# A change to a kernel

A Trainium2 kernel in Tile for eight cores. Each change is traced through the code before it is run; then its result is given, and at the end why.

## The inputs

From the reference program:

~~~python
D_MODEL = 1024
BATCH = 1
SEQ = 1024
DEPTH = 2
GRID_W = 64
CTX_LEN = 256
N_MIXERS = 4
ATT_HEADS = 8
ATT_DK = 64
ATT_DV = 2 * ATT_DK
ATT_QK_WIDTH = ATT_HEADS * 2 * ATT_DK
ATT_WIDTH = ATT_HEADS * ATT_DV
Q_BLOCK = 128
ROPE_BASE = 10000.0
CONF_WIDTH = D_MODEL
CONF_KW = 31
SC_WIDTH = D_MODEL
SC_KW = 3
POOL_WIDTH = D_MODEL
POOL_WINDOWS = (2, 4, 8, 16)
POOL_GROUP = POOL_WIDTH // len(POOL_WINDOWS)
DEEPNORM_ALPHA = (2 * DEPTH) ** 0.25
DEEPNORM_BETA = (8 * DEPTH) ** -0.25
LN_EPS = 1e-5
kernel_name = "hybrid_interleaved_diffusion_block"
_drawn_inputs = setup_float32
def setup_float32(seed: int = 0) -> dict:
    key = jax.random.key(0)
    ks = iter(jax.random.split(key, 64))
    nrm = lambda shape, s: jax.random.normal(next(ks), shape, jnp.float32) * s
    nA, nB, nC, nD = (_layers_of_kind(k) for k in range(N_MIXERS))
    D = D_MODEL
    return {
        "x": nrm((BATCH, SEQ, D), 1.0),
        "c": nrm((BATCH, D), 1.0),
        "ctx": nrm((BATCH, CTX_LEN, D), 1.0),
        "c_ctx": nrm((D,), 1.0),
        "mod_w": nrm((DEPTH, D, 3 * D), D ** -0.5),
        "mod_b": nrm((DEPTH, 3 * D), 0.02),
        "ln_g": 1.0 + nrm((DEPTH, D), 0.05),
        "ln_b": nrm((DEPTH, D), 0.02),
        "attn_w_in": nrm((nA, D, 2 * ATT_QK_WIDTH + 2 * ATT_WIDTH), D ** -0.5),
        "attn_w_out": nrm((nA, ATT_WIDTH, D), ATT_WIDTH ** -0.5 * DEEPNORM_BETA),
        "attn_lambda_q1": nrm((nA, ATT_DK), 0.1),
        "attn_lambda_k1": nrm((nA, ATT_DK), 0.1),
        "attn_lambda_q2": nrm((nA, ATT_DK), 0.1),
        "attn_lambda_k2": nrm((nA, ATT_DK), 0.1),
        "attn_subln_g": 1.0 + nrm((nA, ATT_DV), 0.05),
        "conf_w_in": nrm((nB, D, 3 * CONF_WIDTH), D ** -0.5),
        "conf_dw_w": nrm((nB, CONF_KW, CONF_WIDTH), CONF_KW ** -0.5),
        "conf_dw_b": nrm((nB, CONF_WIDTH), 0.02),
        "conf_ln_g": 1.0 + nrm((nB, CONF_WIDTH), 0.05),
        "conf_ln_b": nrm((nB, CONF_WIDTH), 0.02),
        "conf_w_out": nrm((nB, CONF_WIDTH, D), CONF_WIDTH ** -0.5 * DEEPNORM_BETA),
        "sc_w_in": nrm((nC, D, 4 * SC_WIDTH), D ** -0.5),
        "sc_conv_w": nrm((nC, SC_KW, SC_WIDTH), SC_KW ** -0.5),
        "sc_w_out": nrm((nC, SC_WIDTH, D), SC_WIDTH ** -0.5 * DEEPNORM_BETA),
        "pool_w_in": nrm((nD, D, 2 * POOL_WIDTH), D ** -0.5),
        "pool_w_group": nrm((nD, len(POOL_WINDOWS), POOL_GROUP, POOL_GROUP), POOL_GROUP ** -0.5),
        "pool_scale": 1.0 + nrm((nD, POOL_WIDTH), 0.1),
        "pool_w_out": nrm((nD, POOL_WIDTH, D), POOL_WIDTH ** -0.5 * DEEPNORM_BETA),
    }
def setup_float32(seed=0):
    import zlib
    import numpy as np
    out = dict(_drawn_inputs(seed))
    spreads = {}
    factors = {'mod_b': 5.643,
     'attn_lambda_q1': 200.0,
     'attn_lambda_q2': 45.952,
     'attn_lambda_k2': 23.464,
     'attn_subln_g': 8.0,
     'conf_dw_b': 8.0,
     'conf_ln_g': 8.0,
     'conf_ln_b': 29.984}
    for name, (base, spread) in spreads.items():
        noise = np.random.default_rng([zlib.crc32(name.encode()), seed]).standard_normal(out[name].shape)
        drawn = base * np.exp(spread * noise) if base else spread * noise
        out[name] = __import__('jax').numpy.asarray(drawn.astype(out[name].dtype))
    for name, factor in factors.items():
        out[name] = (out[name] * factor).astype(out[name].dtype)
    return out
def setup_inputs():
    return {k: jnp.asarray(v).astype(jnp.bfloat16) for k, v in setup_float32(0).items()}
~~~

## The kernel

This version passes the check below. Parts that the changes do not touch are left out, as marked.

~~~python
import math
import numpy as np
import ml_dtypes
import concourse.bass as bass
from concourse import mybir
from concourse.libnrt import logical_to_physical_core_id, get_dma_mask_from_physical
BF = mybir.dt.bfloat16
F32 = mybir.dt.float32
AF = mybir.ActivationFunctionType
OP = mybir.AluOpType
AX = mybir.AxisListType
G = [list(range(8))]
# ... lines 13 to 18 stand in the diff
        "ctx": (None, W8, None),
        "mod_w": (None, None, W8),
        "mod_b": (None, W8),
        "conf_dw_w": (None, None, W8),
        "conf_dw_b": (None, W8),
    }
def _consts():
    bf = ml_dtypes.bfloat16
# ... lines 27 to 31 left out
    cos = np.concatenate([np.cos(ang).T] * 2, 0)
    sin = np.concatenate([np.sin(ang).T] * 2, 0)
    rm = np.zeros((128, 128), np.float32)
# ... lines 35 to 47 left out
    cf = np.concatenate([np.eye(128), np.ones((128, 128))], 1).astype(np.float32)
    return cb, cf, cos.astype(bf), sin.astype(bf)
def kernel(tc, ins, outs):
    nc = tc.nc
    out = outs[0]
    pid = nc.partition_id()
    cbn, cfn, cosn, sinn = _consts()
    d_cb = nc.inline_tensor(cbn, "k_cb")
    d_cf = nc.inline_tensor(cfn, "k_cf")
    d_cos = nc.inline_tensor(cosn, "k_cos")
    d_sin = nc.inline_tensor(sinn, "k_sin")
    with tc.sbuf_pool(name="sb", bufs=1) as sb, tc.sbuf_pool(name="wk", bufs=2) as wk, \
            tc.psum_pool(name="ps", bufs=1) as pp, \
            tc.manual_schedule(engines={mybir.EngineType.PE, mybir.EngineType.DVE, mybir.EngineType.Activation}):
        def S(shape, dt, name, tag=None):
            return sb.tile(shape, dt, name=name, tag=tag or name)
        def big():
            return pp.tile([128, 1024], F32, name="big", tag="big", bufs=2)
        def av(name):
            return pp.tile([128, 512], F32, name=name, tag="av", bufs=3)
        pre = [True]
        def misc(shape, dt):
            if pre[0]:
                return pp.tile(shape, dt, name="avm", tag="av", bufs=3)
            return pp.tile(shape, dt, name="misc", tag="misc", bufs=1)
# ... lines 73 to 77 left out
        cf = S([128, 256], F32, "cf")
        warm = S([128, 512], BF, "warm")
# ... lines 80 to 91 left out
        def fill(n):
            fp_ = pp.tile([128, 512], F32, name="fill", tag="misc", bufs=1)
            for _ in range(n):
                nc.tensor.matmul(fp_[:], lhsT=warm[:, 0:128], rhs=warm[:], start=True, stop=True)
        fill(5)
        wi = ins["attn_w_in"][0].rearrange("(k p) n -> p k n", p=128)
        wvz = S([128, 8, 256], BF, "wvz")
        wa = [S([128, 8, 128], BF, f"wa{j}") for j in range(2)]
        ld(out=wa[0][:], in_=wi[:, :, bass.ds(pid * 128, 128)])
        ident = cb[:, 0:128]
        rm = cb[:, 128:256]
# ... lines 103 to 105 left out
        onesb = cb[:, 300:428]
        identf = cf[:, 0:128]
        onesf = cf[:, 128:256]
        mm = nc.tensor.matmul
        negh = S([128, 1], F32, "negh")
        nc.gpsimd.memset(negh[:], -0.5)
        def tr(o, i, idn):
            mm(o, lhsT=i, rhs=idn, start=True, stop=True, is_transpose=True)
# ... lines 114 to 130 left out
        xal = S([128, 4, 8, 2, 160], BF, "xal", "xal")
        xall = [xal[:, j] for j in range(4)]
        colev = []
# ... lines 134 to 148 left out
        mcr = [S([128, 24, 2], F32, f"modc{l}") for l in range(2)]
        with tc.collective(replica_groups=G, shared_outs=[xal[:], mcr[0][:]], sems=5) as cc:
            def agx(j):
                return cc.remote_dma_broadcast_einops(xall[j], xT[:, 2 * j:2 * j + 2, :], remote_sem=cc.sems[j],
                                                      repeat="R p k f -> S p R k f")
            n0 = agx(0)
            nr = cc.remote_dma_broadcast_einops(mcr[0][:].rearrange("p (r i) w -> p r (i w)", i=3), col0[:], remote_sem=cc.sems[4], repeat="R p f -> S p R f")
            cc.wait_inc(cc.sems[4], nr, acquire=[mcr[0][:]], block_collective=True)
            n1, n2, n3 = agx(1), agx(2), agx(3)
            fence0 = cc.wait_inc(cc.sems[0], n0, acquire=[xall[0]])
            cc.wait_inc(cc.sems[1], n1, acquire=[xall[1]])
            cc.wait_inc(cc.sems[2], n2, acquire=[xall[2]])
            fence1 = cc.wait_inc(cc.sems[3], n3, acquire=[xall[3]])
        def after(inst, fence):
            tc.add_manual_dep(inst.ins, fence.ins.name, mybir.DependencyInfo(mybir.DependencyClass.Sync, mybir.DependencyReason.DATA))
# ... lines 164 to 284 stand in the diff
            nc.vector.tensor_scalar_add(ve[:, 0:n], var, eps)
            nc.gpsimd.tensor_tensor(out=dst, in0=ve[:, 0:n], in1=negh[:].to_broadcast([128, n]), op=OP.pow)
        def prep_mod1():
            col1 = modcol(1, mw1)
# ... lines 289 to 319 stand in the diff
            nlam = S([128, 1], F32, "nlam")
            nc.vector.scalar_tensor_tensor(nlam[:], le[:, 1:2], -0.2, le[:, 0:1], op0=OP.add, op1=OP.subtract)
# ... lines 322 to 328 stand in the diff
            acol = S([128, 8], F32, "acol")
            bcol = S([128, 8], F32, "bcol")
            nc.vector.tensor_mul(acol[:], vcol[:, 16:24], mc1[:, 8:16, 0])
# ... lines 332 to 342 stand in the diff
            nc.vector.tensor_copy(wcol[:], wps[:])
            w4 = S([128, 32, 32], BF, "w4")
            nc.gpsimd.tensor_tensor(out=w4[:], in0=wcol[:].unsqueeze(2).to_broadcast([128, 32, 32]),
                                    in1=e4.unsqueeze(1).to_broadcast([128, 32, 32]), op=OP.mult)
            u4 = S([128, 4, 1056], BF, "u4", "mw")
            nc.gpsimd.memset(u4[:, :, 0:16], 0.0)
            nc.gpsimd.memset(u4[:, :, 1036:1056], 0.0)
            W["w4"], W["u4"] = w4, u4
        def gfold(l, key, ks):
# ... lines 352 to 469 stand in the diff
        fill(3)
        st0 = S([128, 2, 6], F32, "st0")
        for h in range(2):
            for k in range(8):
                mm(xps[h][:], lhsT=yA[:, k, :], rhs=wo[:, k, 512 * h:512 * h + 512], start=False, stop=(k == 7))
            nc.vector.bn_stats(st0[:, h, :], xps[h][:])
        fill(7)
        mv0 = S([128, 2], F32, "mv0")
        nc.vector.bn_aggr(mv0[:], st0[:])
# ... lines 479 to 492 left out
        for k in range(8):
            src = tps2[k % 2][:, 128 * (k // 2):128 * (k // 2) + 128]
# ... lines 495 to 502 left out
        nc.gpsimd.tensor_tensor(out=x1[:], in0=x1[:], in1=b0r[:], op=OP.add)
        uT = S([128, 8, 128], BF, "uT", "hx2")
        for j in range(2):
            ga = av("ga")
            gg = av("gg")
            for dst, base in ((gg, 1024), (ga, 0)):
                for i in range(4):
                    c0 = base + 128 * (4 * j + i)
                    for k in range(8):
                        mm(dst[:, 128 * i:128 * i + 128], lhsT=wc[k][:, c0:c0 + 128], rhs=h1[k][:], start=(k == 0), stop=(k == 7))
            th = wk.tile([128, 512], F32, name="thg", tag="th")
# ... lines 514 to 519 stand in the diff
                dst = u4[32 * s:32 * s + 32, :, 15 - s:15 - s + 1024].rearrange("c g (R f) -> c g R f", R=8)
                n += cc.remote_dma_broadcast_einops(dst, uT[:], remote_sem=cc.sems[0],
# ... lines 522 to 537 stand in the diff
            if h == 0:
                sq = S([128, 8, 128], BF, "sq", "hx6")
            for j in range(8):
                for g in range(4):
                    mm(cps[32 * g:32 * g + 32, :], lhsT=w4[:, 8 * g + j, :], rhs=u4[:, g, 512 * h + 4 * j:512 * h + 4 * j + 512],
                       start=(j == 0), stop=(j == 7), tile_position=(0, 32 * g), skip_group_check=True)
            hs = slice(4 * h, 4 * h + 4)
            nc.scalar.activation(cv[:, hs, :].rearrange("p a b -> p (a b)"), cps[:], AF.Identity, bias=vcol[:, 32:33])
            nc.vector.tensor_mul(sq[:, hs, :], cv[:, hs, :], cv[:, hs, :])
        fill(4)
        stp = misc([128, 8, 2], F32)
        for k in range(8):
            for a, src in enumerate((cv, sq)):
                mm(stp[:, k, a:a + 1], lhsT=src[:, k, :], rhs=onesb[:, 0:1], start=(k == 0 and a == 0), stop=True,
                   skip_group_check=True)
# ... lines 553 to 557 left out
        with tc.collective(replica_groups=G, shared_outs=[ct[:], sta[:]], sems=2) as cc:
            n = cc.remote_dma_broadcast_einops(ct[:], cv[:], remote_sem=cc.sems[0], rearrange="R p S f -> S p R f")
            n2 = cc.remote_dma_broadcast_einops(sta[:], stl[:], remote_sem=cc.sems[1], rearrange="R p S f -> S p R f")
            cc.wait_inc(cc.sems[1], n2, acquire=[sta[:]])
            cc.wait_inc(cc.sems[0], n, acquire=[ct[:]])
# ... lines 563 to 567 left out
        nc.vector.scalar_tensor_tensor(va[:], me[:, 1:2], 1.0 / 1024, nm2[:], op0=OP.mult, op1=OP.add)
        rst = S([128, 2], F32, "rst")
        rsqrt_(rst[:, 0:1], va[:], EPS)
        nc.vector.scalar_tensor_tensor(rst[:, 1:2], me[:, 0:1], -1.0 / 1024, rst[:, 0:1], op0=OP.mult, op1=OP.mult)
        bps = misc([128, 256], F32)
        for a in range(2):
            mm(bps[:, 128 * a:128 * a + 128], lhsT=rst[:, a:a + 1].to_broadcast([128, 128]), rhs=identf, start=(a == 0),
               stop=True, skip_group_check=True)
        bst = S([128, 2, 128], BF, "bst")
# ... lines 577 to 583 stand in the diff
        fill(6)
        for h in range(2):
            sl = slice(4 * h, 4 * h + 4)
            nc.vector.tensor_mul(n1[:, sl, :], ct[:, sl, :], bst[:, 0:1, :].to_broadcast([128, 4, 128]))
# ... lines 588 to 597 stand in the diff
                for k in kk:
                    mm(fps[h][:], lhsT=y2[:, k, :], rhs=wco[:, k, sl], start=False, stop=(k == 7))
        st1 = S([128, 2, 6], F32, "st1")
        for h in range(2):
            nc.vector.bn_stats(st1[:, h, :], fps[h][:])
        mv1 = S([128, 2], F32, "mv1")
        nc.vector.bn_aggr(mv1[:], st1[:])
        rst1 = S([128, 1], F32, "rst1")
        rsqrt_(rst1[:], mv1[:, 1:2], EPS / (ALPHA * ALPHA))
        xf = S([128, 1024], BF, "xf", "asb")
# ... lines 608 to 618 left out
        with tc.collective(replica_groups=G, shared_outs=[wo[:]], sems=NP) as cc:
            for arm in tc.SwitchCoreId([mybir.EngineType.Pool], n=128):
# ... lines 621 to 624 left out
                if me_ == 0:
                    cc.wait_entry_barrier(synchronizes=[wo[:]])
                    tot = sum(bin(get_dma_mask_from_physical(logical_to_physical_core_id(base + r), ph)).count("1")
                              for r in range(1, 8))
                    for i in range(NP):
                        cc.wait_inc(cc.sems[i], tot, acquire=[wo[:, :, CW * i:CW * i + CW]])
                else:
                    for i in range(NP):
                        cs = slice(CW * i, CW * i + CW)
                        cc.remote_dma(wo[:, me_, cs], xf[:, cs], remote_sem=cc.sems[i], pid=ph % 8,
# ... lines 635 to 639 left out
~~~

## The check

Each version is built for the chip and then run in the instruction-level simulator with its race detector on. The run must end, and the outputs must be finite and agree with the reference within bounds. A version can fail by a data race, a semaphore race, a deadlock, NaN or inf, wrong values, a read of memory that it has not written, or a refusal by the build. The simulator fills memory that was never written with NaN and refuses most reads of bytes that still belong to an earlier tile. Tile gives a tile its slot at its first write; tiles of one tag take their slots in the order in which the code first writes them, while other ready work may be reordered; a deadlock over slots is found when the kernel is built. The race detector takes semaphore waits and drains, with what follows from them, as order. Queue order serves between TensorE's matmuls and transposes, except in the row-tile case below; on another engine it does not order a compute instruction's write after an earlier compute instruction's read, whatever the distance. It also counts as data races, when nothing orders them, two engines on one PSUM bank and 32-partition quadrant, reads included; two matmuls from different row tiles of one tiling mode into one bank and quadrant; and two Pool instructions in which different Q7 cores both read or both write the same 16 partitions, the cores being counted from each operand's start partition. A wait on an engine's compute instruction covers its earlier compute instructions. Most reads of SBUF or PSUM bytes last written under another tensor's name are refused, padding included.

## Change 1, to the kernel above

~~~diff
--- before.py
+++ after.py
@@ -13,6 +13,8 @@
 W8 = ("core_a", "core_b", "hbm")
 ALPHA = math.sqrt(2.0)
 EPS = 1e-5
+LR_LO, LR_HI = math.exp(-60.0), math.exp(60.0)
+NSUM = 2048
 def input_shard_spec():
     return {
         "x": (None, W8, None),
@@ -164,121 +166,121 @@
         def ldl(fence, **kw):
             after(nc.sync.dma_start(**kw), fence)
         ldl(colev[0], out=wa[1][:], in_=wi[:, :, bass.ds(pid * 128 + 1024, 128)])
-        for j in (2, 3):
-            ldl(fence1, out=wvz[:, :, 128 * (j - 2):128 * (j - 2) + 128], in_=wi[:, :, bass.ds(pid * 128 + j * 1024, 128)])
-        mw1 = S([128, 8, 384], BF, "mw1", "mw")
-        ldl(fence1, out=mw1[:], in_=ins["mod_w"][1].rearrange("(k p) n -> p k n", p=128))
         cos = S([128, 1024], BF, "cos")
         sin = S([128, 1024], BF, "sin")
-        ldl(fence1, out=cos[:], in_=d_cos[:])
-        ldl(fence1, out=sin[:], in_=d_sin[:])
-        ldl(fence1, out=cf[:], in_=d_cf[:])
+        ldl(fence0, out=cos[:], in_=d_cos[:])
+        ldl(fence0, out=sin[:], in_=d_sin[:])
+        for j in (2, 3):
+            ldl(fence0, out=wvz[:, :, 128 * (j - 2):128 * (j - 2) + 128], in_=wi[:, :, bass.ds(pid * 128 + j * 1024, 128)])
+        mw1 = S([128, 8, 384], BF, "mw1", "mw")
+        ldl(fence0, out=mw1[:], in_=ins["mod_w"][1].rearrange("(k p) n -> p k n", p=128))
+        wo = S([128, 8, 1024], BF, "wo")
+        ldl(fence0, out=cf[:], in_=d_cf[:])
+        lq = S([64, 4], BF, "lq")
+        for j, n in enumerate(["attn_lambda_q1", "attn_lambda_k1", "attn_lambda_q2", "attn_lambda_k2"]):
+            ldl(fence0, out=lq[:, j:j + 1], in_=ins[n].rearrange("o p -> p o"))
+        sg = S([128, 128], BF, "sg")
+        ldl(fence0, out=sg[:], in_=ins["attn_subln_g"][0].partition_broadcast(128))
+        vrow = S([33, 128], BF, "vrow")
+        ldl(fence0, out=vrow[0:8, :], in_=ins["conf_ln_g"].rearrange("o (k p) -> (o k) p", p=128))
+        ldl(fence0, out=vrow[8:16, :], in_=ins["conf_ln_b"].rearrange("o (k p) -> (o k) p", p=128))
+        ldl(fence0, out=vrow[16:24, :], in_=ins["ln_g"][0:1].rearrange("o (k p) -> (o k) p", p=128))
+        ldl(fence0, out=vrow[24:32, :], in_=ins["ln_b"][0:1].rearrange("o (k p) -> (o k) p", p=128))
+        ldl(fence0, out=vrow[32:33, :], in_=ins["conf_dw_b"][:])
+        wcr = S([32, 128], BF, "wcr")
+        nc.vector.memset(wcr[:], 0.0)
+        ldl(fence0, out=wcr[0:31, :], in_=ins["conf_dw_w"][0])
+        ldl(fence0, out=wo[:], in_=ins["attn_w_out"][0].rearrange("(k p) n -> p k n", p=128))
+        W = {}
+        wc = []
+        rowb = []
         def modcols(l):
             sc = mcr[l]
             nc.vector.tensor_scalar_add(sc[:, 8:16, :], sc[:, 8:16, :], 1.0)
             return sc
-        def gate_fold(l, w, mc):
+        def misc1(shape, dt):
+            return pp.tile(shape, dt, name="misc", tag="misc", bufs=1)
+        def gate_diag(l, mc):
             gc = S([128, 8], F32, f"gatec{l}")
-            nc.vector.tensor_scalar_mul(gc[:], mc[:, 16:24, 0], (0.25 if l else 1.0) / ALPHA)
+            nc.vector.tensor_scalar_mul(gc[:], mc[:, 16:24, 0], 1.0 / ALPHA)
             gd = S([128, 8, 128], BF, f"gated{l}", "gated")
             for k in range(8):
                 nc.vector.tensor_scalar_mul(gd[:, k, :], ident, gc[:, k:k + 1])
-            gr = S([128, 1024], BF, f"gater{l}", "gater")
-            for h in range(2):
-                ps = misc([128, 512], F32)
-                mm(ps[:], lhsT=onesb, rhs=gd[:, 4 * h:4 * h + 4, :].rearrange("p a b -> p (a b)"), start=True, stop=True)
-                nc.vector.tensor_copy(gr[:, 512 * h:512 * h + 512], ps[:])
-            if w is None:
-                return gr
-            for k in range(8):
-                nc.vector.tensor_mul(w[:, k, :], w[:, k, :], gr[:])
+            W["gd", l] = gd
+            W["gr", l] = S([128, 1024], BF, f"gater{l}", "gater")
+        def gate_mm(l, h):
+            ps = misc1([128, 512], F32)
+            mm(ps[:], lhsT=onesb, rhs=W["gd", l][:, 4 * h:4 * h + 4, :].rearrange("p a b -> p (a b)"), start=True, stop=True)
+            W["gps", l, h] = ps
+        def gate_ev(l, h):
+            nc.vector.tensor_copy(W["gr", l][:, 512 * h:512 * h + 512], W["gps", l, h][:])
         mc0 = modcols(0)
         hx = [S([128, 1024], BF, f"hx{k}") for k in range(8)]
         hc = [S([128, 256], BF, f"hc{k}") for k in range(8)]
-        for k in range(8):
+        qT = S([128, 1024], BF, "qT")
+        kT = S([128, 1280], BF, "kT")
+        qk0 = [big(), big()]
+        qk1 = [av("qps1"), av("kps1")]
+        def mod_x(k):
             xa = xall[k // 2]
             nc.vector.tensor_scalar(hx[k][:].rearrange("p (r f) -> p r f", r=8), xa[:, :, k % 2, 0:128],
                                     mc0[:, 8 + k, 0:1], mc0[:, k, 0:1], op0=OP.mult, op1=OP.add)
             nc.scalar.activation(hc[k][:].rearrange("p (r f) -> p r f", r=8), xa[:, :, k % 2, 128:160], AF.Identity,
                                  scale=mc0[:, 8 + k, 1:2], bias=mc0[:, k, 1:2])
-        qps, kps, kcps = big(), big(), av("kcps")
-        for kk in (range(0, 2), range(2, 4), range(4, 6), range(6, 8)):
-            for ps, w in ((qps, wa[0]), (kps, wa[1])):
+        for j in range(4):
+            kk = (2 * j, 2 * j + 1)
+            for k in kk:
+                mod_x(k)
+            for dst, w, h in ((qk0[0], 0, 0), (qk0[1], 1, 0), (qk1[1], 1, 1), (qk1[0], 0, 1)):
                 for k in kk:
-                    for h in range(2):
-                        mm(ps[:, 512 * h:512 * h + 512], lhsT=w[:, k, :], rhs=hx[k][:, 512 * h:512 * h + 512],
-                           start=(k == 0), stop=(k == 7))
-            for k in kk:
-                mm(kcps[:, 0:256], lhsT=wa[1][:, k, :], rhs=hc[k][:], start=(k == 0), stop=(k == 7))
-        qz = [[S([128, 512], BF, f"q{m}{h}") for h in range(2)] for m in range(2)]
-        for h in range(2):
-            nc.gpsimd.memset(qz[0][h][64:128, :], 0.0)
-            nc.gpsimd.memset(qz[1][h][0:64, :], 0.0)
-        lq = S([64, 4], BF, "lq")
-        for j, n in enumerate(["attn_lambda_q1", "attn_lambda_k1", "attn_lambda_q2", "attn_lambda_k2"]):
-            ldl(fence1, out=lq[:, j:j + 1], in_=ins[n].rearrange("o p -> p o"))
-        sg = S([128, 128], BF, "sg")
-        ldl(fence1, out=sg[:], in_=ins["attn_subln_g"][0].partition_broadcast(128))
-        vrow = S([33, 128], BF, "vrow")
-        ldl(fence1, out=vrow[0:8, :], in_=ins["conf_ln_g"].rearrange("o (k p) -> (o k) p", p=128))
-        ldl(fence1, out=vrow[8:16, :], in_=ins["conf_ln_b"].rearrange("o (k p) -> (o k) p", p=128))
-        ldl(fence1, out=vrow[16:24, :], in_=ins["ln_g"][0:1].rearrange("o (k p) -> (o k) p", p=128))
-        ldl(fence1, out=vrow[24:32, :], in_=ins["ln_b"][0:1].rearrange("o (k p) -> (o k) p", p=128))
-        ldl(fence1, out=vrow[32:33, :], in_=ins["conf_dw_b"][:])
-        wcr = S([32, 128], BF, "wcr")
-        nc.vector.memset(wcr[:], 0.0)
-        ldl(fence1, out=wcr[0:31, :], in_=ins["conf_dw_w"][0])
-        wo = S([128, 8, 1024], BF, "wo")
-        ldl(fence1, out=wo[:], in_=ins["attn_w_out"][0].rearrange("(k p) n -> p k n", p=128))
-        rq_ps = {}
-        kTs = [S([128, 512], BF, "kT0"), S([128, 512], BF, "kT1"), S([128, 256], BF, "kTc")]
-        qbs = {}
-        def evac(which, h):
-            qb = wk.tile([128, 512], BF, name="qb", bufs=4)
-            nc.scalar.copy(qb[:], (qps if which == "q" else kps)[:, 512 * h:512 * h + 512])
-            qbs[which, h] = qb
-        def rope(which, h, ps):
+                    mm(dst[:, 0:512], lhsT=wa[w][:, k, :], rhs=hx[k][:, 512 * h:512 * h + 512], start=(k == 0), stop=(k == 7))
+            if j == 0:
+                gate_diag(0, mc0)
+                gate_mm(0, 0)
+            elif j == 1:
+                gate_ev(0, 0)
+                gate_mm(0, 1)
+            elif j == 2:
+                gate_ev(0, 1)
+        qb = {}
+        def evac(which, h, eng):
+            t = wk.tile([128, 512], BF, name="qb", bufs=4)
+            src = (qk0, qk1)[h][which]
+            (nc.scalar.copy if eng == "a" else nc.vector.tensor_copy)(t[:], src[:, 0:512])
+            t1 = wk.tile([128, 512], BF, name="t1", bufs=4)
+            nc.gpsimd.tensor_tensor(out=t1[:], in0=t[:], in1=cos[:, 512 * h:512 * h + 512], op=OP.mult)
+            qb[which, h] = t, t1
+        def rope_mm(which, h, ps):
+            mm(ps, lhsT=rm, rhs=qb[which, h][0][:], start=True, stop=True)
+            qb[which, h] += (ps,)
+        def rope(which, h):
+            _, t1, ps = qb[which, h]
             sl = slice(512 * h, 512 * h + 512)
-            qb = qbs[which, h]
-            mm(ps[:], lhsT=rm, rhs=qb[:], start=True, stop=True)
-            t1 = wk.tile([128, 512], BF, name="t1")
             t2 = wk.tile([128, 512], BF, name="t2")
-            nc.vector.tensor_mul(t1[:], qb[:], cos[:, sl])
-            nc.vector.tensor_mul(t2[:], ps[:], sin[:, sl])
-            if which == "q":
-                nc.vector.tensor_add(qz[0][h][0:64, :], t1[0:64, :], t2[0:64, :])
-                nc.vector.tensor_add(qz[1][h][64:128, :], t1[64:128, :], t2[64:128, :])
-            else:
-                nc.vector.tensor_add(kTs[h][:], t1[:], t2[:])
-        vts = [S([128, 2, 129], BF, f"vt{p}") for p in range(5)]
-        for p in range(5):
-            nc.gpsimd.memset(vts[p][:, :, 128:129], 1.0)
+            nc.vector.tensor_mul(t2[:], ps, sin[:, sl])
+            nc.vector.tensor_add((qT, kT)[which][:, sl], t1[:], t2[:])
+        vts = [S([128, 129], BF, f"vt{t}") for t in range(10)]
+        for t in range(10):
+            nc.gpsimd.memset(vts[t][:, 128:129], 1.0)
         gz = S([128, 8, 128], F32, "gz")
         sg4 = S([128, 128], F32, "sg4")
-        def vz(p, ps):
-            for i in range(2):
-                t = 2 * p + i
-                for k in range(8):
-                    mm(ps[:, 256 * i:256 * i + 256], lhsT=hx[k][:, 128 * t:128 * t + 128], rhs=wvz[:, k, :],
-                       start=(k == 0), stop=(k == 7))
-            pv = ps[:].rearrange("p (a b) -> p a b", a=2)
-            th = wk.tile([128, 2, 128], F32, name="th")
-            nc.scalar.activation(th[:], pv[:, :, 128:256], AF.Tanh, scale=0.5)
-            nc.vector.tensor_copy(vts[p][:, :, 0:128], pv[:, :, 0:128])
-            nc.vector.scalar_tensor_tensor(gz[:, 2 * p:2 * p + 2, :], th[:], 1.0, pv[:, :, 128:256],
-                                           op0=OP.add, op1=OP.mult)
-            nc.gpsimd.tensor_tensor(out=gz[:, 2 * p:2 * p + 2, :], in0=gz[:, 2 * p:2 * p + 2, :],
-                                    in1=sg4[:].unsqueeze(1).to_broadcast([128, 2, 128]), op=OP.mult)
+        def vz(t):
+            ps = misc1([128, 256], F32)
+            for k in range(8):
+                mm(ps[:], lhsT=hx[k][:, 128 * t:128 * t + 128], rhs=wvz[:, k, :], start=(k == 0), stop=(k == 7))
+            th = wk.tile([128, 128], F32, name="th")
+            nc.vector.tensor_copy(vts[t][:, 0:128], ps[:, 0:128])
+            nc.scalar.activation(th[:], ps[:, 128:256], AF.Tanh, scale=0.5)
+            nc.vector.scalar_tensor_tensor(gz[:, t, :], th[:], 1.0, ps[:, 128:256], op0=OP.add, op1=OP.mult)
+            nc.gpsimd.tensor_tensor(out=gz[:, t, :], in0=gz[:, t, :], in1=sg4[:], op=OP.mult)
         def vctx():
-            ps = misc([128, 512], F32)
+            ps = misc1([128, 256], F32)
             for i in range(2):
                 for k in range(8):
                     mm(ps[:, 128 * i:128 * i + 128], lhsT=hc[k][:, 128 * i:128 * i + 128], rhs=wvz[:, k, 0:128],
                        start=(k == 0), stop=(k == 7))
-            nc.vector.tensor_copy(vts[4][:, :, 0:128], ps[:, 0:256].rearrange("p (a b) -> p a b", a=2))
-        wc = []
-        rowb = []
-        W = {}
+            for i in range(2):
+                nc.vector.tensor_copy(vts[8 + i][:, 0:128], ps[:, 128 * i:128 * i + 128])
         def rsqrt_(dst, var, eps):
             n = dst.shape[1]
             ve = wk.tile([128, 4], F32, name="ve")
@@ -289,31 +291,21 @@
             with tc.collective(replica_groups=G, shared_outs=[mcr[1][:]], sems=1) as cc:
                 n = cc.remote_dma_broadcast_einops(mcr[1][:].rearrange("p (r i) w -> p r (i w)", i=3), col1[:],
                                                    remote_sem=cc.sems[0], repeat="R p f -> S p R f")
-                fence2 = cc.wait_inc(cc.sems[0], n, acquire=[mcr[1][:]])
-            wco = S([128, 8, 1024], BF, "wco", "xal")
-            ldl(fence2, out=wco[:], in_=ins["conf_w_out"][0].rearrange("(k p) n -> p k n", p=128))
-            W["wco"] = wco
+                cc.wait_inc(cc.sems[0], n, acquire=[mcr[1][:]])
             wci = ins["conf_w_in"][0].rearrange("(k p) n -> p k n", p=128)
             for k in range(8):
                 w = S([128, 3072], BF, f"wc{k}")
-                ldl(fence2, out=w[:], in_=wci[:, k, :])
+                ldl(colev[1], out=w[:], in_=wci[:, k, :])
                 wc.append(w)
             for nm in ("ln_g", "ln_b"):
                 t = S([128, 1024], BF, f"{nm}0")
-                ldl(fence2, out=t[:], in_=ins[nm][0].partition_broadcast(128))
+                ldl(colev[1], out=t[:], in_=ins[nm][0].partition_broadcast(128))
                 rowb.append(t)
-            W["fence2"] = fence2
-        evac("q", 0)
-        evac("k", 0)
-        evac("q", 1)
-        evac("k", 1)
-        nc.scalar.copy(kTs[2][:], kcps[:, 0:256])
-        nc.vector.tensor_scalar_mul(sg4[:], sg[:], 0.4)
         def prep_lambda():
             lpf = S([64, 2], F32, "lpf")
             nc.vector.tensor_mul(lpf[:, 0:1], lq[:, 0:1], lq[:, 1:2])
             nc.vector.tensor_mul(lpf[:, 1:2], lq[:, 2:3], lq[:, 3:4])
-            lps = misc([128, 2], F32)
+            lps = misc1([128, 2], F32)
             mm(lps[:], lhsT=onesf[0:64, :], rhs=lpf[:], start=True, stop=True)
             le = S([128, 2], F32, "le")
             nc.scalar.activation(le[:], lps[:], AF.Exp)
@@ -322,7 +314,7 @@
             W["nlam"] = nlam
         def prep_vec():
             mc1 = modcols(1)
-            vps = misc([128, 33], BF)
+            vps = misc1([128, 33], BF)
             tr(vps[:], vrow[:], cb[0:33, 0:33])
             vcol = S([128, 33], F32, "vcol")
             nc.vector.tensor_copy(vcol[:], vps[:])
@@ -332,11 +324,15 @@
             nc.vector.tensor_mul(bcol[:], vcol[:, 24:32], mc1[:, 8:16, 0])
             nc.vector.tensor_add(bcol[:], bcol[:], mc1[:, 0:8, 0])
             W["mc1"], W["vcol"], W["acol"], W["bcol"] = mc1, vcol, acol, bcol
+            gate_diag(1, mc1)
         def prep_conv():
             wrep = S([32, 4, 4, 32], BF, "wrep")
             nc.gpsimd.tensor_tensor(out=wrep[:], in0=wcr[:].rearrange("p (g c) -> p g c", g=4).unsqueeze(2).to_broadcast([32, 4, 4, 32]),
                                     in1=msk.unsqueeze(1).unsqueeze(3).to_broadcast([32, 4, 4, 32]), op=OP.mult)
-            wps = misc([128, 32], F32)
+            W["wrep"] = wrep
+        def prep_conv2():
+            wrep = W["wrep"]
+            wps = misc1([128, 32], F32)
             for g in range(4):
                 mm(wps[:, 8 * g:8 * g + 8], lhsT=wrep[:, g].rearrange("p s c -> p (s c)"), rhs=sel, start=True, stop=True)
             wcol = S([128, 32], BF, "wcol")
@@ -352,118 +348,215 @@
             def f():
                 w = wo if l == 0 else W["wco"]
                 for k in ks:
-                    nc.vector.tensor_mul(w[:, k, :], w[:, k, :], W[key][:])
+                    nc.vector.tensor_mul(w[:, k, :], w[:, k, :], W["gr", l][:])
             return f
-        def post0():
+        evac(0, 0, "a")
+        evac(1, 0, "d")
+        evac(1, 1, "a")
+        evac(0, 1, "a")
+        rope_mm(0, 0, qk0[0][:, 512:1024])
+        rope_mm(1, 0, qk0[1][:, 512:1024])
+        rope(0, 0)
+        rope(1, 0)
+        kcps = misc1([128, 256], F32)
+        for k in range(8):
+            mm(kcps[:], lhsT=wa[1][:, k, :], rhs=hc[k][:], start=(k == 0), stop=(k == 7))
+        nc.scalar.copy(kT[:, 1024:1280], kcps[:])
+        rope_mm(1, 1, av("rk1")[:])
+        rope_mm(0, 1, av("rq1")[:])
+        nc.gpsimd.tensor_scalar_mul(sg4[:], sg[:], 0.4)
+        vz(0)
+        pre[0] = False
+        yT = S([128, 8, 128], BF, "yT")
+        lrs = S([128, 16], F32, "lrs")
+        og = S([128, 8, 128], BF, "og")
+        rs = S([128, 8], F32, "rs")
+        pts = {}
+        accs = {}
+        def score(s):
+            qh, kt = s // 10, s % 10
+            sp = big()
+            ks = slice(128 * kt, 128 * kt + 128)
+            for m in range(2):
+                hp = slice(64 * m, 64 * m + 64)
+                mm(sp[:, 512 * m:512 * m + 512], lhsT=kT[hp, ks], rhs=qT[hp, 512 * qh:512 * qh + 512], start=True, stop=True)
+            p = wk.tile([128, 1024], BF, name="pexp", bufs=4)
+            nc.scalar.activation(p[:], sp[:], AF.Exp, scale=0.125)
+            pts[s] = p
+        def slot(b, i):
+            return b[i // 3][:, 129 * (i % 3):129 * (i % 3) + 129]
+        def attend(s):
+            qh, kt = s // 10, s % 10
+            if kt == 0:
+                accs[qh] = [av(f"acc{b}") for b in range(3)]
+            p = pts[s]
+            for i in range(8):
+                c0 = 512 * (i % 2) + 128 * (i // 2)
+                mm(slot(accs[qh], i), lhsT=p[:, c0:c0 + 128], rhs=vts[kt][:], start=(kt == 0 and i % 3 == 0),
+                   stop=(kt == 9), skip_group_check=True)
+        def NB(b):
+            return 3 if b < 2 else 2
+        def view(acc, b):
+            return acc[b][:, 0:129 * NB(b)].rearrange("p (a c) -> p a c", c=129)
+        def rows(qh, src):
+            lr = lrs[:, 8 * qh:8 * qh + 8]
+            for b in range(3):
+                nc.vector.reciprocal(lr[:, 3 * b:3 * b + NB(b)], src(b)[:, :, 128])
+            lm = S([128, 4], F32, f"lm{qh}")
+            nc.vector.tensor_scalar_mul(lm[:], lr.rearrange("p (a b) -> p a b", b=2)[:, :, 1], W["nlam"][:])
+            return lr, lm
+        def diag_t(qh, ptiles, copies):
+            dg = wk.tile([128, 4, 128], BF, name="dg", bufs=1)
+            for i in range(4):
+                nc.vector.tensor_scalar_mul(dg[:, i, :], ident, rs[:, 4 * qh + i:4 * qh + i + 1])
+                t = ptiles[i // 2]
+                mm(t[:, 128 * (i % 2):128 * (i % 2) + 128], lhsT=og[:, 4 * qh + i, :], rhs=dg[:, i, :], start=True, stop=True)
+            for j in range(2):
+                copies[j](yT[:, 4 * qh + 2 * j:4 * qh + 2 * j + 2, :].rearrange("p a b -> p (a b)"), ptiles[j])
+        def evac0():
+            asb = S([128, 9, 129], F32, "asb")
+            for b in range(3):
+                nc.vector.tensor_copy(asb[:, 3 * b:3 * b + NB(b), :], view(accs[0], b))
+            W["asb"] = asb
+        def post0a():
+            asb = W["asb"]
+            lr, lm = rows(0, lambda b: asb[:, 3 * b:3 * b + NB(b), :])
+            W["o0"] = S([128, 4, 128], F32, "o0")
+            for i in range(4):
+                t0 = wk.tile([128, 128], F32, name="t0", bufs=4)
+                nc.gpsimd.tensor_scalar_mul(t0[:], asb[:, 2 * i, 0:128], lr[:, 2 * i:2 * i + 1])
+                nc.vector.scalar_tensor_tensor(W["o0"][:, i, :], asb[:, 2 * i + 1, 0:128], lm[:, i:i + 1], t0[:],
+                                               op0=OP.mult, op1=OP.add)
+        def post0b():
+            ss = S([128, 4], F32, "ss0")
+            for i in range(4):
+                o = W["o0"][:, i, :]
+                jk = wk.tile([128, 128], F32, name="jk")
+                nc.vector.scalar_tensor_tensor(jk[:], o, 1.0 / 128, o, op0=OP.mult, op1=OP.mult, accum_out=ss[:, i:i + 1])
+                nc.gpsimd.tensor_tensor(out=og[:, i, :], in0=o, in1=gz[:, i, :], op=OP.mult)
+            rsqrt_(rs[:, 0:4], ss[:], EPS)
+        def post0c():
+            pt = misc1([128, 512], F32)
+            diag_t(0, (pt[:, 0:256], pt[:, 256:512]), (nc.vector.tensor_copy, nc.vector.tensor_copy))
+        def safe_attention():
+            qz = S([128, 2, 128], BF, "qz", "jk0")
+            nc.vector.memset(qz[:], 0.0)
+            with tc.For_i(0, 8) as qt:
+                for m in range(2):
+                    hp = slice(64 * m, 64 * m + 64)
+                    nc.vector.tensor_copy(qz[hp, m, :], qT[hp, bass.ds(qt * 128, 128)])
+                ls = wk.tile([128, 4], F32, name="ls")
+                mx = wk.tile([128, 4], F32, name="mxs")
+                acc = av("sacc")
+                for m in range(2):
+                    sa, sc = big(), big()
+                    q = qz[:, m, :]
+                    mm(sa[:, 0:512], lhsT=q, rhs=kT[:, 0:512], start=True, stop=True)
+                    mm(sa[:, 512:1024], lhsT=q, rhs=kT[:, 512:1024], start=True, stop=True)
+                    mm(sc[:, 0:256], lhsT=q, rhs=kT[:, 1024:1280], start=True, stop=True)
+                    nc.vector.tensor_reduce(mx[:, 0:1], sa[:], axis=AX.X, op=OP.max)
+                    nc.vector.tensor_reduce(mx[:, 1:2], sc[:, 0:256], axis=AX.X, op=OP.max)
+                    nc.vector.tensor_tensor(out=mx[:, 2:3], in0=mx[:, 0:1], in1=mx[:, 1:2], op=OP.max)
+                    nc.vector.tensor_scalar_mul(mx[:, 3:4], mx[:, 2:3], -0.125)
+                    pa = wk.tile([128, 1024], BF, name="pa", tag="pexp", bufs=4)
+                    pb = wk.tile([128, 1024], BF, name="pb", tag="pexp", bufs=4)
+                    nc.scalar.activation(pa[:], sa[:], AF.Exp, scale=0.125, bias=mx[:, 3:4])
+                    nc.scalar.activation(pb[:, 0:256], sc[:, 0:256], AF.Exp, scale=0.125, bias=mx[:, 3:4])
+                    for k2 in range(5):
+                        tpp = misc([128, 2, 128], BF)
+                        for i in range(2):
+                            kt = 2 * k2 + i
+                            tr(tpp[:, i, :], pa[:, 128 * kt:128 * kt + 128] if kt < 8 else pb[:, 128 * (kt - 8):128 * (kt - 8) + 128], ident)
+                        pT = wk.tile([128, 2, 128], BF, name="pT", tag="t1", bufs=4)
+                        nc.vector.tensor_copy(pT[:], tpp[:])
+                        for i in range(2):
+                            mm(acc[:, 256 * m:256 * m + 129], lhsT=pT[:, i, :], rhs=vts[2 * k2 + i][:],
+                               start=(k2 == 0 and i == 0), stop=(k2 == 4 and i == 1))
+                    nc.vector.reciprocal(ls[:, m:m + 1], acc[:, 256 * m + 128:256 * m + 129])
+                nc.vector.tensor_mul(ls[:, 2:3], ls[:, 1:2], W["nlam"][:])
+                t0 = wk.tile([128, 128], F32, name="st0", tag="t0", bufs=4)
+                nc.vector.tensor_scalar_mul(t0[:], acc[:, 0:128], ls[:, 0:1])
+                oo = wk.tile([128, 128], F32, name="so", tag="t0", bufs=4)
+                nc.vector.scalar_tensor_tensor(oo[:], acc[:, 256:384], ls[:, 2:3], t0[:], op0=OP.mult, op1=OP.add)
+                jk = wk.tile([128, 128], F32, name="sjk", tag="jk")
+                nc.vector.scalar_tensor_tensor(jk[:], oo[:], 1.0 / 128, oo[:], op0=OP.mult, op1=OP.mult, accum_out=ls[:, 3:4])
+                rr = wk.tile([128, 4], F32, name="srs")
+                rsqrt_(rr[:, 0:1], ls[:, 3:4], EPS)
+                nc.vector.scalar_tensor_tensor(og[:, bass.ds(qt, 1), :].rearrange("p a b -> p (a b)"), oo[:], rr[:, 0:1],
+                                               gz[:, bass.ds(qt, 1), :].rearrange("p a b -> p (a b)"), op0=OP.mult, op1=OP.mult)
+            nc.vector.memset(rs[:], 1.0)
             tp = misc([128, 4, 128], BF)
             for i in range(4):
-                tr(tp[:, i, :], ys[i][:], ident)
+                tr(tp[:, i, :], og[:, i, :], ident)
             nc.vector.tensor_copy(yT[:, 0:4, :], tp[:])
-        ys = [S([128, 128], BF, f"ys{i}") for i in range(4)]
-        vz(0, av("vz"))
-        rope("q", 0, av("rq"))
-        rope("k", 0, av("rq"))
-        vz(1, av("vz"))
-        prep_mod1()
-        rope("k", 1, av("rq"))
-        vz(2, av("vz"))
-        rope("q", 1, av("rq"))
-        prep_lambda()
-        prep_conv()
-        vz(3, av("vz"))
-        W["gr0"] = gate_fold(0, None, mc0)
-        vctx()
-        pre[0] = False
-        hooks = {(0, 3): gfold(0, "gr0", (0,)), (0, 4): gfold(0, "gr0", (1,)), (0, 5): gfold(0, "gr0", (2,)),
-                 (0, 6): gfold(0, "gr0", (3,)), (0, 7): prep_vec, (0, 8): gfold(0, "gr0", (4,)),
-                 (1, 1): gfold(0, "gr0", (5,)), (1, 3): post0, (1, 4): gfold(0, "gr0", (6, 7)),
-                 (1, 5): lambda: W.update(gr1=gate_fold(1, None, W["mc1"])),
-                 (1, 6): gfold(1, "gr1", (0,)), (1, 7): gfold(1, "gr1", (1,)), (1, 8): gfold(1, "gr1", (2,))}
-        yT = S([128, 8, 128], BF, "yT")
-        for qh in range(2):
-            qs = slice(512 * qh, 512 * qh + 512)
-            accs = [av(f"acc{b}") for b in range(3)]
-            def slot(i):
-                return accs[i // 3][:, 129 * (i % 3):129 * (i % 3) + 129]
-            pts = {}
-            def score(kt):
-                sp = big()
-                ks = slice(128 * (kt % 4), 128 * (kt % 4) + 128)
-                kt_ = kTs[kt // 4]
-                mm(sp[:, 0:512], lhsT=kt_[:, ks], rhs=qz[0][qh][:], start=True, stop=True)
-                mm(sp[:, 512:1024], lhsT=kt_[:, ks], rhs=qz[1][qh][:], start=True, stop=True)
-                p = wk.tile([128, 1024], BF, name="pexp", bufs=4)
-                nc.scalar.activation(p[:], sp[:], AF.Exp, scale=0.125)
-                pts[kt] = p
-            score(0)
-            for kt in range(10):
-                if kt < 9:
-                    score(kt + 1)
-                if (qh, kt) in hooks:
-                    hooks[qh, kt]()
-                p = pts[kt]
-                for i in range(8):
-                    mm(slot(i), lhsT=p[:, 512 * (i % 2) + 128 * (i // 2):512 * (i % 2) + 128 * (i // 2) + 128],
-                       rhs=vts[kt // 2][:, kt % 2, :], start=(kt == 0 and i % 3 == 0), stop=(kt == 9), skip_group_check=True)
-            if qh == 0:
-                asb = S([128, 9, 129], F32, "asb")
-                for b in range(3):
-                    nb = 3 if b < 2 else 2
-                    (nc.scalar.copy if b == 1 else nc.vector.tensor_copy)(
-                        asb[:, 3 * b:3 * b + nb, :], accs[b][:, 0:129 * nb].rearrange("p (a c) -> p a c", c=129))
-                def slot(i):
-                    return asb[:, i, :]
-            lr = S([128, 8], F32, f"lr{qh}")
-            for b in range(3):
-                nb = 3 if b < 2 else 2
-                src = asb[:, 3 * b:3 * b + nb, :] if qh == 0 else accs[b][:, 0:129 * nb].rearrange("p (a c) -> p a c", c=129)
-                nc.vector.reciprocal(lr[:, 3 * b:3 * b + nb], src[:, :, 128])
-            lm = S([128, 4], F32, f"lm{qh}")
-            nc.vector.tensor_scalar_mul(lm[:], lr[:].rearrange("p (a b) -> p a b", b=2)[:, :, 1], W["nlam"][:])
-            o = S([128, 4, 128], F32, f"o{qh}")
-            ss = S([128, 4], F32, f"ss{qh}")
-            rs = S([128, 4], F32, f"rs{qh}")
-            t0s = []
-            for i in range(4):
-                t0 = wk.tile([128, 128], F32, name="t0", bufs=4)
-                if qh == 0:
-                    nc.vector.tensor_scalar_mul(t0[:], slot(2 * i)[:, 0:128], lr[:, 2 * i:2 * i + 1])
-                else:
-                    nc.scalar.activation(t0[:], slot(2 * i)[:, 0:128], AF.Copy, scale=lr[:, 2 * i:2 * i + 1])
-                t0s.append(t0)
-            if qh == 1:
-                fill(12)
-            for pr in range(2):
-                for i in (2 * pr, 2 * pr + 1):
-                    nc.vector.scalar_tensor_tensor(o[:, i, :], slot(2 * i + 1)[:, 0:128], lm[:, i:i + 1], t0s[i][:],
-                                                   op0=OP.mult, op1=OP.add)
-                for i in (2 * pr, 2 * pr + 1):
-                    jk = wk.tile([128, 128], F32, name="jk")
-                    nc.vector.scalar_tensor_tensor(jk[:], o[:, i, :], 1.0 / 128, o[:, i, :], op0=OP.mult, op1=OP.mult,
-                                                   accum_out=ss[:, i:i + 1])
-                rsqrt_(rs[:, 2 * pr:2 * pr + 2], ss[:, 2 * pr:2 * pr + 2], EPS)
-            if qh == 0:
-                for i in range(4):
-                    nc.vector.scalar_tensor_tensor(ys[i][:], o[:, i, :], rs[:, i:i + 1], gz[:, i, :], op0=OP.mult, op1=OP.mult)
+        hooks = {0: [lambda: vz(1), lambda: rope(1, 1)], 1: [lambda: vz(2), lambda: rope(0, 1)], 2: [lambda: vz(3)],
+                 3: [lambda: vz(4), prep_mod1], 4: [lambda: vz(5)], 5: [lambda: vz(6)], 6: [lambda: vz(7)], 7: [vctx],
+                 8: [prep_lambda, prep_conv, gfold(0, 0, (0,))], 9: [gfold(0, 0, (1,)), prep_conv2],
+                 11: [post0a], 12: [post0b], 13: [gfold(0, 0, (2, 3))], 14: [post0c], 15: [gfold(0, 0, (4, 5))],
+                 16: [gfold(0, 0, (6,))], 17: [gfold(0, 0, (7,))], 18: [prep_vec]}
+        score(0)
+        score(1)
+        for s in range(20):
+            if s < 18:
+                score(s + 2)
+            for f in hooks.get(s, ()):
+                f()
+            attend(s)
+            if s == 9:
+                evac0()
+        lr, lm = rows(1, lambda b: view(accs[1], b))
+        inr = S([128, 16], F32, "inr")
+        nc.vector.tensor_scalar(inr[:], lrs[:], LR_HI, None, op0=OP.is_lt)
+        cnt = S([128, 1], F32, "cnt")
+        nc.vector.scalar_tensor_tensor(inr[:], lrs[:], LR_LO, inr[:], op0=OP.is_gt, op1=OP.mult, accum_out=cnt[:])
+        fps_ = misc([1, 1], F32)
+        mm(fps_[:], lhsT=cnt[:], rhs=onesf[:, 0:1], start=True, stop=True)
+        o1 = S([128, 4, 128], F32, "o1")
+        ss1 = S([128, 4], F32, "ss1")
+        for i in range(4):
+            t0 = wk.tile([128, 128], F32, name="t0", bufs=4)
+            nc.scalar.activation(t0[:], slot(accs[1], 2 * i)[:, 0:128], AF.Copy, scale=lr[:, 2 * i:2 * i + 1])
+            nc.vector.scalar_tensor_tensor(o1[:, i, :], slot(accs[1], 2 * i + 1)[:, 0:128], lm[:, i:i + 1], t0[:],
+                                           op0=OP.mult, op1=OP.add)
+        flag = S([1, 1], mybir.dt.int32, "flag")
+        nc.scalar.copy(flag[:], fps_[:])
+        for i in range(4):
+            o = o1[:, i, :]
+            jk = wk.tile([128, 128], F32, name="jk")
+            if i < 2:
+                nc.scalar.activation(jk[:], o, AF.Square, scale=1.0 / math.sqrt(128.0), accum_out=ss1[:, i:i + 1])
             else:
-                tp = misc([128, 4, 128], BF)
-                for i in range(4):
-                    y = wk.tile([128, 128], BF, name="y")
-                    nc.vector.scalar_tensor_tensor(y[:], o[:, i, :], rs[:, i:i + 1], gz[:, 4 + i, :], op0=OP.mult, op1=OP.mult)
-                    tr(tp[:, i, :], y[:], ident)
-                nc.vector.tensor_copy(yT[:, 4:8, :], tp[:])
+                nc.vector.scalar_tensor_tensor(jk[:], o, 1.0 / 128, o, op0=OP.mult, op1=OP.mult, accum_out=ss1[:, i:i + 1])
+        for i in range(4):
+            e = nc.gpsimd if i < 3 else nc.vector
+            if i == 3:
+                rsqrt_(rs[:, 4:8], ss1[:], EPS)
+            e.tensor_tensor(out=og[:, 4 + i, :], in0=o1[:, i, :], in1=gz[:, 4 + i, :], op=OP.mult)
+        fill(10)
+        fv = nc.values_load(flag[0:1, 0:1], min_val=0, max_val=NSUM)
+        with tc.If(fv < NSUM):
+            safe_attention()
+        wact2 = S([1, 1], F32, "wact2")
+        nc.scalar.activation(wact2[:], warm[0:1, 0:1], AF.Silu)
+        pt1 = [big(), big()]
+        diag_t(1, [t[:, 0:256] for t in pt1], (nc.vector.tensor_copy, nc.scalar.copy))
         yA = S([128, 8, 128], BF, "yA", "xT")
         with tc.collective(replica_groups=G, shared_outs=[yA[:]], sems=1) as cc:
             n = cc.remote_dma_broadcast_einops(yA[:], yT[:], remote_sem=cc.sems[0], rearrange="R p S f -> S p R f")
             fence3 = cc.wait_inc(cc.sems[0], n, acquire=[yA[:]])
         vcol, acol, bcol, w4, u4 = W["vcol"], W["acol"], W["bcol"], W["w4"], W["u4"]
         g0r, b0r = rowb
+        wco = S([128, 8, 1024], BF, "wco", "xal")
+        ldl(fence3, out=wco[:], in_=ins["conf_w_out"][0].rearrange("(k p) n -> p k n", p=128))
+        W["wco"] = wco
         g1r = S([128, 1024], BF, "ln_g1", "cos")
         b1r = S([128, 1024], BF, "ln_b1", "sin")
         ldl(fence3, out=g1r[:], in_=ins["ln_g"][1].partition_broadcast(128))
         ldl(fence3, out=b1r[:], in_=ins["ln_b"][1].partition_broadcast(128))
-        wco = W["wco"]
-        gfold(1, "gr1", (3, 4, 5, 6, 7))()
+        gate_mm(1, 0)
+        gate_ev(1, 0)
+        gate_mm(1, 1)
+        gate_ev(1, 1)
         xps = [av("xp0"), av("xp1")]
         for h in range(2):
             mm(xps[h][:], lhsT=ident, rhs=xo[:, 512 * h:512 * h + 512], start=True, stop=False)
@@ -514,6 +607,8 @@
             nc.scalar.activation(th[:], gg[:], AF.Tanh, scale=0.5)
             nc.vector.scalar_tensor_tensor(uT[:, 4 * j:4 * j + 4, :].rearrange("p a b -> p (a b)"), th[:], 1.0, ga[:],
                                            op0=OP.add, op1=OP.mult)
+            if j == 0:
+                gfold(1, 1, range(4))()
         with tc.collective(replica_groups=G, shared_outs=[u4[:]], sems=1) as cc:
             n = 0
             for s in range(4):
@@ -522,16 +617,14 @@
                                                     rearrange="R (g c) S f -> S c g R f", sizes={"g": 4})
             cc.wait_inc(cc.sems[0], n, acquire=[u4[:]])
         zs = S([128, 8, 128], BF, "zs", "hx3")
+        gfold(1, 1, range(4, 8))()
         for j in range(2):
             gg = av("zz")
             for i in range(4):
                 c0 = 2048 + 128 * (4 * j + i)
                 for k in range(8):
                     mm(gg[:, 128 * i:128 * i + 128], lhsT=wc[k][:, c0:c0 + 128], rhs=h1[k][:], start=(k == 0), stop=(k == 7))
-            th = wk.tile([128, 512], F32, name="thz", tag="th")
-            nc.scalar.activation(th[:], gg[:], AF.Tanh, scale=0.5)
-            nc.vector.scalar_tensor_tensor(zs[:, 4 * j:4 * j + 4, :].rearrange("p a b -> p (a b)"), th[:], 1.0, gg[:],
-                                           op0=OP.add, op1=OP.mult)
+            nc.scalar.activation(zs[:, 4 * j:4 * j + 4, :].rearrange("p a b -> p (a b)"), gg[:], AF.Silu)
         cv = S([128, 8, 128], BF, "cv", "hx4")
         for h in range(2):
             cps = av("conv")
@@ -577,7 +670,7 @@
         nc.vector.tensor_copy(bst[:].rearrange("p a b -> p (a b)"), bps[:])
         y2 = S([128, 8, 128], BF, "y2", "hx7")
         n1 = S([128, 8, 128], BF, "n1", "wvz")
-        thv = S([128, 8, 128], F32, "thv", "gz")
+        thv = S([128, 8, 128], BF, "thv", "gz")
         fps = [av("fp0"), av("fp1")]
         for h in range(2):
             mm(fps[h][:], lhsT=ident, rhs=x1[:, 512 * h:512 * h + 512], start=True, stop=False)
@@ -588,10 +681,10 @@
             nc.vector.tensor_add(n1[:, sl, :], n1[:, sl, :], bst[:, 1:2, :].to_broadcast([128, 4, 128]))
             for k in range(4 * h, 4 * h + 4):
                 nc.vector.tensor_scalar(n1[:, k, :], n1[:, k, :], vcol[:, k:k + 1], vcol[:, 8 + k:9 + k], op0=OP.mult, op1=OP.add)
-            nc.scalar.activation(thv[:, sl, :], n1[:, sl, :], AF.Tanh, scale=0.5)
-            t3 = wk.tile([128, 4, 128], BF, name="t3")
-            nc.vector.tensor_mul(t3[:], n1[:, sl, :], zs[:, sl, :])
-            nc.vector.scalar_tensor_tensor(y2[:, sl, :], thv[:, sl, :], 1.0, t3[:], op0=OP.add, op1=OP.mult)
+            nc.scalar.activation(thv[:, sl, :], n1[:, sl, :], AF.Silu)
+        for h in range(2):
+            sl = slice(4 * h, 4 * h + 4)
+            nc.vector.tensor_mul(y2[:, sl, :], thv[:, sl, :], zs[:, sl, :])
         for kk in (range(4), range(4, 8)):
             for h in range(2):
                 sl = slice(512 * h, 512 * h + 512)
~~~

### Trace

1. Hunks in order.
   - Constants LR_LO, LR_HI and NSUM.
   - Weight loads move from fence1 to fence0. gate_fold splits into gate_diag, gate_mm and gate_ev on tag "misc" (bufs=1).
   - Q and K projections go to two big() tiles (qk0) and two av tiles (qk1). qT and kT replace qz and kTs. evac, rope_mm, rope and vz are rewritten, with vts split into ten tiles.
   - prep_mod1 loses fence2, and the wco load moves behind fence3 in tag "xal". prep_vec gains gate_diag, and prep_conv is split.
   - The attention loop becomes 20 steps with hooks and K=64 scores. A count flag guards an If around safe_attention. diag_t replaces the transposes.
   - Tanh forms become Silu for zs and thv, thv becomes bf16, and gfold(1) moves later.

2. PSUM total. `big` is [128,1024] F32, two banks, bufs=2: four banks. `av` is one bank, bufs=3: three. `misc` is one. The sum is 8, the whole of PSUM, so every further tile of a tag must wait for a release.

3. Gate fold on "misc". j=0 runs gate_mm(0,0), j=1 runs gate_ev(0,0) before gate_mm(0,1), and j=2 runs gate_ev(0,1). Each tile is read before the next is first written. The tag "gated" is reused by gate_diag(1, mc1) in prep_vec at s=18, after both gate_mm(0,·). "gater" is rewritten by gate_ev(1,0) after the last gfold(0,0,(7,)) at s=17. Closed.

4. Big slots before attention. qk0[0] and qk0[1] hold projections in bank 0 of the pair and rope products in bank 1 (`qk0[0][:, 512:1024]`). Their readers, evac(0,0), evac(1,0), rope(0,0) and rope(1,0), all come before `score(0)`. Afterwards score(s+2) waits for the exp of score(s), which ACT runs in order. Closed.

5. K=64 scores: do two row tiles meet in one bank? m=0 uses partitions 0:64 and writes sp[:, 0:512]; m=1 uses 64:128 and writes sp[:, 512:1024]. These are different banks, as the Trainium skill's PSUM page requires of different row tiles. A reused slot puts the same m into the same bank, after an exp. Closed by the column offset `512 * m`.

6. Av slots, by first write. qk1[1] and qk1[0] take two. evac(1,1) and evac(0,1) on ACT release both. `rope_mm(1, 1, av("rk1")[:])` and `rope_mm(0, 1, av("rq1")[:])` then hold two tiles, leaving one slot free. Their only readers are rope(1,1) and rope(0,1), through `nc.vector.tensor_mul(t2[:], ps, sin[:, sl])`. Where are these called?
   `hooks = {0: [lambda: vz(1), lambda: rope(1, 1)], 1: [lambda: vz(2), lambda: rope(0, 1)], ...`
   rope(1,1) is in step 0 and rope(0,1) in step 1.

7. Step s=0 by hand: score(2); vz(1); rope(1,1), which frees rk1; then attend(0). At kt==0 attend(0) creates `[av(f"acc{b}") for b in range(3)]` and writes i=0..7. i=0 first-writes acc0, i=3 first-writes acc1, i=6 first-writes acc2. With rq1 still live, two slots are free: acc0 and acc1 fit. acc2 needs a third, which only the release of rq1 can give.

8. Can rq1 be released while PE waits at i=6 of attend(0)? Its reader is in hook 1. The DVE stream after rope(1,1) is: vz(2)'s `nc.vector.tensor_copy(vts[t][:, 0:128], ps[:, 0:128])`, vz(2)'s scalar_tensor_tensor on gz, then rope(0,1)'s tensor_mul. The copy of vz(2) reads matmuls that PE has after attend(0): the PE stream is attend(0), score(3), vz(2).
   So PE waits for rope(0,1) on DVE, DVE waits for vz(2) on PE, and vz(2) is behind attend(0).

9. Could reordering break the cycle? The kernel sits in `tc.manual_schedule(engines={mybir.EngineType.PE, mybir.EngineType.DVE, mybir.EngineType.Activation})`. Both engines in the cycle are named there, and the code's hand-placed score-ahead and hook order depends on their keeping the written order. If DVE could move rope(0,1) ahead of vz(2), the cycle would open, since rope(0,1) needs only qb and rq1, both ready. With the order kept on both engines' sides of the cycle as written, it does not. No other av tile can be given up: qps1 and kps1 are already counted free and rk1 is counted released. Finding: a slot cycle, met at step 0 of attention.

10. Later av uses: evac0 reads accs[0] right after attend(9), before attend(10) writes accs[1], with nothing else of the tag between. That place is sound. xp0 and xp1 follow the readers of accs[1].

11. Misc during attention, the tile of `modcol` in `prep_mod1` aside: each of vz, vctx, lps, wps, pt and vps is evacuated by DVE or ACT in its own hook, before the next first write. vz's DVE and ACT readers share a bank and are serialized by dependency tracking. Closed.

12. Accumulators: slots are 129 wide, three per bank (387 of 512 columns). start is set at i=0, 3 and 6 only, for kt==0; the other groups' columns find their bits cleared and overwrite. This follows the Trainium skill's PSUM page on groups sharing a bank. Closed.

13. Flag: lrs is 128 by 16, giving 2048 = NSUM. rows(0,…) and rows(1,…) write 3+3+2 columns each, so all 16 are written before inr. The matmul of cnt with ones gives an exact integer. asb's ninth block stays unwritten, but only indices 0..7 are read. Closed.

14. Silu scale: previously zs and the n1 product each carried a factor 2, offset by 0.25 in the gate. Both become true Silu and the gate factor becomes 1.0/ALPHA. Consistent. diag_t computes og transposed times diag(rs), which equals the earlier scaled transpose.

15. wco in "xal" needs 16384 bytes against xal's 20480 per partition. Its load is issued after fence3, and its first reader gfold(1,1,range(4)) comes later. Closed.

16. Weighing: the cycle of steps 7 and 8 does not depend on timing; it follows from three av slots, a live rq1 and three accumulators. The only doubt is whether the scheduler may move a DVE instruction despite manual_schedule. No other place shows a fault. The forecast is a slot deadlock, found when the kernel is built.

Verdict before the run: it deadlocks (chance of passing: 14 in 100).

### Result

The version deadlocked.

~~~text
concourse.bass_interp.DeadlockException: Deadlock detected!
Tile u4_756 (needed by I-757, InstMemset from kernel.py::344) is waiting for a slot of tag 'mw' of pool 'sb' (bufs=1); all of that tag's slots are held by mw1_233.
Tile acc2_456 (needed by I-463, InstMatmult from kernel.py::395) is waiting for a slot of tag 'av' of pool 'ps' (bufs=3); all of that tag's slots are held by acc0_454, acc1_455, rq1_401.
If the tiles on a line above must be live at the same time, raise bufs= for their tag or give some of them another tag.
Core 0, ins I-464, InstMatmult from kernel.py::395 deadlocked waiting for instruction I-463, InstMatmult from kernel.py::395 to start in instruction I-464
Core 0, ins I-466, InstMatmult from kernel.py::382 deadlocked waiting for instruction I-464, InstMatmult from kernel.py::395 to start in instruction I-466
Core 0, ins I-467, InstMatmult from kernel.py::382 deadlocked waiting for instruction I-466, InstMatmult from kernel.py::382 to start in instruction I-467
Core 0, ins I-469, InstActivation from kernel.py::384 deadlocked waiting for instruction I-466, InstMatmult from kernel.py::382 to complete in instruction I-469
Core 0, ins I-469, InstActivation from kernel.py::384 deadlocked waiting for instruction I-467, InstMatmult from kernel.py::382 to complete in instruction I-469
Core 0, ins I-471, InstMatmult from kernel.py::270 deadlocked waiting for instruction I-467, InstMatmult from kernel.py::382 to start in instruction I-471
Core 0, ins I-472, InstMatmult from kernel.py::270 deadlocked waiting for instruction I-471, InstMatmult from kernel.py::270 to start in instruction I-472
Core 0, ins I-473, InstMatmult from kernel.py::270 deadlocked waiting for instruction I-472, InstMatmult from kernel.py::270 to start in instruction I-473
Core 0, ins I-475, InstMatmult from kernel.py::270 deadlocked waiting for instruction I-474, InstMatmult from concourse/kernel
~~~

## Trying a fix

Steps 7 and 8 found it. The `av` line is `acc2_456` of `attend(0)`, kept out by `acc0_454`, `acc1_455` and `rq1_401`. The `u4_756` line, behind `mw1_233`, follows because `prep_mod1` is never reached. Repair: put `rope(0, 1)`, the only reader of `rq1`, before `attend(0)`.

~~~diff
--- before.py
+++ after.py
@@ -490,5 +490,5 @@
                 tr(tp[:, i, :], og[:, i, :], ident)
             nc.vector.tensor_copy(yT[:, 0:4, :], tp[:])
-        hooks = {0: [lambda: vz(1), lambda: rope(1, 1)], 1: [lambda: vz(2), lambda: rope(0, 1)], 2: [lambda: vz(3)],
+        hooks = {0: [lambda: vz(1), lambda: rope(1, 1), lambda: rope(0, 1)], 1: [lambda: vz(2)], 2: [lambda: vz(3)],
                  3: [lambda: vz(4), prep_mod1], 4: [lambda: vz(5)], 5: [lambda: vz(6)], 6: [lambda: vz(7)], 7: [vctx],
                  8: [prep_lambda, prep_conv, gfold(0, 0, (0,))], 9: [gfold(0, 0, (1,)), prep_conv2],
~~~

Both rotated products are now read in step 0, so the free slot and those of `rk1` and `rq1` serve the three accumulators. `t1` has four buffers for four products and `t2` frees in order, so no count grows. The main risk is hidden: `modcol`, left out, now runs in `prep_mod1` with all `av` slots taken, and the `If` with its loop has not yet been reached. Passing is more likely than not. Chance of passing: 66 in 100.

The patched version passed the check.

The run confirms that reading `rq1` before `attend(0)` opens the cycle, that `u4_756` needed no edit, and that the left-out `modcol` fits; the patched version was not run on a chip. The patch cures the fault. It gives up spreading the two rope products over hooks 0 and 1. Both could also stand before `score(0)`; no run tried that.

## Why change 1 failed

A slot stays taken until its tile's last use, and under `tc.manual_schedule` PE and DVE kept their written order. The message's lines show that order on PE. For DVE it follows from the message naming `rq1_401` as a holder, though the inputs of its only reader were ready. Before the change, each rope product was read inside the `rope` call that made it, and all these calls stood before the first accumulator, so no product's slot was held into the attention loop.

On a chip. The build stops while the instructions are being ordered, so no program exists and nothing reaches a chip.

The trace in hindsight. The forecast was right, and by the real cause. Steps 7 and 8 decided it, and the three holders that the message names are those that step 7 counted.

Step 14 holds: the 0.25 offset two tanh forms that give 2 times 2, so with two Silu the factor 1.0/ALPHA is right.

The result settles the doubt left in steps 9 and 16: the written order held, and nothing opened the cycle.

The trace did not mention the second waiting tile, u4_756 on "mw". The patched version keeps that sharing unchanged and passes.

To carry over. When tiles of a tag are left live across the start of manually ordered work that needs more tiles of that tag, count the slots at the first write of each new tile, and check that the reader freeing the last old tile does not stand behind work that the blocked engine has yet to issue.
